# A change to a kernel

A Trainium2 kernel in raw Bass. Each change is traced through the code before it is run; then its result is given, and at the end why.

## The inputs

From the reference program:

~~~python
D_MODEL = 2048
BATCH = 1
SEQ = 256
DEPTH = 1
BRANCH_WIDTH = 1024
N_BRANCHES = 3
BLOCK_Q = 128
NORM_EPS = 1e-6
DA_HEADS = 8
DA_HEAD_DIM = 64
DA_V_DIM = 2 * DA_HEAD_DIM
ML_HEADS = 4
ML_QK_DIM = 128
ML_V_DIM = 256
ML_CONV = 4
ML_CHUNK = 64
ML_QK_WIDTH = 2 * ML_HEADS * ML_QK_DIM
DSA_HEADS = 8
DSA_LATENT = 256
DSA_V_DIM = 128
IDX_HEADS = 16
IDX_DIM = 64
IDX_TOPK_MAX = 256
IN_SPLITS = (
    DA_HEADS * 2 * DA_HEAD_DIM,
    DA_HEADS * 2 * DA_HEAD_DIM,
    DA_HEADS * DA_V_DIM,
    BRANCH_WIDTH,
    ML_QK_WIDTH,
    ML_HEADS * ML_V_DIM,
    2 * ML_HEADS,
    BRANCH_WIDTH,
    BRANCH_WIDTH,
    DSA_HEADS * DSA_LATENT,
    DSA_LATENT,
    IDX_HEADS * IDX_DIM,
    IDX_DIM,
    IDX_HEADS,
    BRANCH_WIDTH,
    N_BRANCHES * D_MODEL,
)
N_IN = sum(IN_SPLITS)
kernel_name = "hybrid_diffattn_mlstm_dsa_gated"
_drawn_inputs = setup_inputs
def setup_inputs(seed: int = 0) -> dict:
    key = jax.random.key(seed)
    ks = jax.random.split(key, 16)
    nrm = jax.random.normal
    f32 = jnp.float32
    x = nrm(ks[0], (BATCH, SEQ, D_MODEL), f32)
    pre_norm_g = 1.0 + 0.02 * nrm(ks[1], (DEPTH, D_MODEL), f32)
    w_in = nrm(ks[2], (DEPTH, D_MODEL, N_IN), f32) * (D_MODEL ** -0.5)
    da_lambda = 0.1 * nrm(ks[3], (DEPTH, 4, DA_HEAD_DIM), f32)
    da_norm_g = 1.0 + 0.02 * nrm(ks[4], (DEPTH, DA_V_DIM), f32)
    ml_conv_w = nrm(ks[5], (DEPTH, ML_CONV, ML_QK_WIDTH), f32) * (ML_CONV ** -0.5)
    ml_conv_b = 0.02 * nrm(ks[6], (DEPTH, ML_QK_WIDTH), f32)
    base = jnp.stack([jnp.zeros((ML_HEADS,), f32), jnp.linspace(3.0, 6.0, ML_HEADS, dtype=f32)])
    ml_gate_b = base[None] + 0.1 * nrm(ks[7], (DEPTH, 2, ML_HEADS), f32)
    ml_norm_g = 1.0 + 0.02 * nrm(ks[8], (DEPTH, ML_V_DIM), f32)
    dsa_kv_norm_g = 1.0 + 0.02 * nrm(ks[9], (DEPTH, DSA_LATENT), f32)
    dsa_ik_norm_g = 1.0 + 0.02 * nrm(ks[10], (DEPTH, IDX_DIM), f32)
    dsa_w_uv = nrm(ks[11], (DEPTH, DSA_HEADS, DSA_LATENT, DSA_V_DIM), f32) * (DSA_LATENT ** -0.5)
    w_branch = nrm(ks[12], (DEPTH, N_BRANCHES, BRANCH_WIDTH, D_MODEL), f32) * (BRANCH_WIDTH ** -0.5)
    w_out = nrm(ks[13], (DEPTH, D_MODEL, D_MODEL), f32) * (D_MODEL ** -0.5)
    post_norm_g = 1.0 + 0.02 * nrm(ks[14], (DEPTH, D_MODEL), f32)
    return {"x": x, "pre_norm_g": pre_norm_g, "w_in": w_in, "da_lambda": da_lambda,
            "da_norm_g": da_norm_g, "ml_conv_w": ml_conv_w, "ml_conv_b": ml_conv_b,
            "ml_gate_b": ml_gate_b, "ml_norm_g": ml_norm_g, "dsa_kv_norm_g": dsa_kv_norm_g,
            "dsa_ik_norm_g": dsa_ik_norm_g, "dsa_w_uv": dsa_w_uv, "w_branch": w_branch,
            "w_out": w_out, "post_norm_g": post_norm_g}
def setup_inputs(seed=0):
    import zlib
    import numpy as np
    out = dict(_drawn_inputs(seed))
    spreads = {}
    factors = {'da_lambda': 8.0,
     'da_norm_g': 4.81,
     'ml_conv_b': 8.0,
     'ml_norm_g': 7.666,
     'dsa_kv_norm_g': 8.0,
     'dsa_ik_norm_g': 3.815,
     'post_norm_g': 3.942}
    for name, (base, spread) in spreads.items():
        noise = np.random.default_rng([zlib.crc32(name.encode()), seed]).standard_normal(out[name].shape)
        drawn = base * np.exp(spread * noise) if base else spread * noise
        out[name] = __import__('jax').numpy.asarray(drawn.astype(out[name].dtype))
    for name, factor in factors.items():
        out[name] = (out[name] * factor).astype(out[name].dtype)
    return out
~~~

## The kernel

This version passes the check below. Parts that the changes do not touch are left out, as marked.

~~~python
import math
from contextlib import ExitStack
import concourse.bass as bass
from concourse import mybir
F32 = mybir.dt.float32
F32R = mybir.dt.float32r
ALU = mybir.AluOpType
ACT = mybir.ActivationFunctionType
AX = mybir.AxisListType
P = 128
D_MODEL = 2048
SEQ = 256
TILES = SEQ // P
# ... lines 14 to 19 left out
DA_HEADS, DA_DIM, DA_V = 8, 64, 128
ML_HEADS, ML_QK, ML_V, ML_CONV = 4, 128, 256, 4
DSA_HEADS, DSA_LATENT, DSA_V = 8, 256, 128
# ... lines 23 to 36 left out
GROUP = 512
# ... lines 38 to 78 left out
class Steps:
    def __init__(self, engine, sem):
        self.engine, self.sem, self.base, self.k, self.per, self.i = engine, sem, 0, 0, 0, 0
    def enter(self, i, per):
        self.base, self.i, self.per, self.k = self.base + self.k, i, per, 0
    def leave(self, turns):
        assert self.k == self.per, (self.k, self.per)
        self.base, self.k, self.per, self.i = self.base + turns * self.per, 0, 0, 0
    def step(self, instruction):
        self.k += 1
        instruction.then_inc(self.sem, 1)
        self.engine.wait_ge(self.sem, self.i * self.per + (self.base + self.k))
def build(nc, x, pre_norm_g, w_in, da_lambda, da_norm_g, ml_conv_w, ml_conv_b, ml_gate_b, ml_norm_g,
          dsa_kv_norm_g, dsa_ik_norm_g, dsa_w_uv, w_branch, w_out, post_norm_g, out):
    with ExitStack() as ctx:
        def sb(name, shape, dt=F32):
            return ctx.enter_context(nc.sbuf_tensor(name, shape, dt))
        def sem(name):
            return ctx.enter_context(nc.semaphore(name))
        xboth = sb("xboth", [P, KT, 2, SEQ], F32R)
        xhi, xlo = xboth[:, :, 0, :], xboth[:, :, 1, :]
        raw = sb("raw", [P, RING, UNIT_KT, GROUP])
        whi = sb("whi", [P, RING, UNIT_KT, GROUP], F32R)
        wlo = sb("wlo", [P, RING, UNIT_KT, GROUP], F32R)
        area0 = sb("area0", [P, TILES, 4096])
        area1 = sb("area1", [P, TILES, 4096])
        yhi = sb("yhi", [P, YT, SEQ], F32R)
        ylo = sb("ylo", [P, YT, SEQ], F32R)
        chi = sb("chi", [P, 2, SEQ], F32R)
        clo = sb("clo", [P, 2, SEQ], F32R)
        mixed = sb("mixed", [P, TILES, D_MODEL])
        scratch = sb("scratch", [P, 3330])
        small = sb("small", [P, TILES, SMALL])
# ... lines 112 to 118 stand in the diff
        da_g = sb("da_g", [P, DA_V])
        ml_g = sb("ml_g", [P, ML_V])
        kv_g = sb("kv_g", [P, DSA_LATENT])
        ik_g = sb("ik_g", [P, IDX_DIM])
        gate_b = sb("gate_b", [P, 2 * ML_HEADS])
        tiny = sb("tiny", [P, 168])
        ssx, rstdx, half_rstdx = tiny[:, 0:2], tiny[:, 2:4], tiny[:, 154:156]
        sskv, rstdkv = tiny[:, 4:8], tiny[:, 8:12]
        neglam, lam2 = tiny[:, 12:13], tiny[:, 14:16]
        da_negmax_c = tiny[:, 16:20]
        da_sum_c = tiny[:, 20:24]
        da_rsum_c = tiny[:, 24:28]
        acol_h, guard_h = tiny[:, 28:30], tiny[:, 30:32]
        den, rden = tiny[:, 32:34], tiny[:, 34:36]
        dsa_negmax_c, dsa_sum_c, dsa_rsum_c = tiny[:, 36:38], tiny[:, 38:40], tiny[:, 40:42]
        da_ss = tiny[:, 44:60].rearrange("p (h t) -> p h t", t=TILES)
        ml_ss = tiny[:, 60:68].rearrange("p (h t) -> p h t", t=TILES)
        sso, rstdo = tiny[:, 68:76].rearrange("p (t g) -> p t g", t=TILES), tiny[:, 76:78]
        acol = tiny[:, 80:88].rearrange("p (t h) -> p t h", t=TILES)
        guard = tiny[:, 88:96].rearrange("p (t h) -> p t h", t=TILES)
# ... lines 139 to 144 stand in the diff
        sqrt_first = tiny[:, 167:168]
        one = tiny[:, 142:143]
        spare = [tiny[:, 143 + n:144 + n] for n in range(10)]
        def view(base, at, *shape):
            n = 1
            for s in shape:
                n *= s
            flat = base[:, at:at + n]
            if len(shape) == 2:
                return flat.rearrange("p (a b) -> p a b", a=shape[0])
# ... lines 155 to 160 stand in the diff
        da_qk = view(early, 0, 2, TILES, P)
        da_qkT = view(early, 768, 2, SEQ)
        da_s = view(early, 1280, 2, 3 * P)
        da_a = view(early, 2048, 3 * P)
        da_aT = view(early, 2432, 3 * P)
        da_sig = view(early, 2816, TILES, P)
        da_o = view(early, 3072, TILES, P)
        da_sq = view(early, 3328, TILES, P)
        ml_qk = view(early, 0, 2, TILES, P)
        ml_xT = view(early, 512, 2, ML_CONV - 1 + SEQ)
        ml_cT = view(early, 1030, 2, SEQ)
        ml_sT = view(early, 1542, 2, SEQ)
        ml_E = view(early, 2054, 3 * P)
        ml_w = view(early, 2438, 3 * P)
        ml_h = view(early, 2822, TILES, ML_V)
        ml_sq = view(early, 3334, TILES, ML_V)
        c_sb = view(area1[:, 0, :], 0, TILES, DSA_LATENT)
        cT = view(scratch, 0, 2, SEQ)
        ikT = view(scratch, 512, SEQ)
        ml_v = view(scratch, 768, TILES, ML_V + 1)
        ml_to = view(scratch, 1282, TILES, ML_V)
        ml_tz = view(scratch, 1794, TILES, ML_V)
# ... lines 183 to 192 stand in the diff
        prod = view(area1[:, 1, :], 1024, TILES, GROUP)
        room0, room1 = area1[:, 0, 2048:3072], area1[:, 1, 2048:3072]
        iqT = [area0[:, g, 2048:2048 + 4 * SEQ].rearrange("p (j s) -> p j s", j=4) for g in range(2)]
        idx_acc = view(scratch, 2048, 3 * P)
        select = view(scratch, 768, 3 * P)
        idx_relu = view(room1, 0, 2, 3 * P)
        dsa_q = ya_blk[:, :, :]
        dsa_qT = view(scratch, 2432, 2, SEQ)
        dsa_pT = view(room1, 512, 3 * P)
        dsa_s = view(scratch, 1152, 3 * P)
        dsa_sig = view(scratch, 1536, TILES, P)
        yb_T = [view(room0, 0, 4, SEQ), view(scratch, 768, 4, SEQ)]
# ... lines 205 to 210 left out
        stream = [[ctx.enter_context(nc.psum_tensor(f"stream{g}{t}", [P, GROUP], F32)) for t in range(TILES)]
                  for g in range(2)]
        M = [ctx.enter_context(nc.psum_tensor(f"mixer{n}", [P, GROUP], F32)) for n in range(4)]
# ... lines 214 to 233 left out
        masks_ready = sem("masks_ready")
# ... lines 235 to 238 left out
        xhi_ready, xlo_ready = sem("xhi_ready"), sem("xlo_ready")
        lam_sum_ready, lam_exp_ready = sem("lam_sum_ready"), sem("lam_exp_ready")
# ... lines 241 to 247 stand in the diff
        da_scores, da_negmax, da_exp, da_attn = sem("da_scores"), sem("da_negmax"), sem("da_exp"), sem("da_attn")
# ... lines 249 to 255 stand in the diff
        ml_w_ready, ml_num, ml_h_ready, ml_pool = sem("ml_w_ready"), sem("ml_num"), sem("ml_h_ready"), sem("ml_pool")
        ml_toz, ml_gated = sem("ml_toz"), sem("ml_gated")
# ... lines 258 to 282 left out
        def _(sp):
            def load_group(units, part, i, k0, source, col, ahead=False, waited=False):
                for u in range(units):
                    k = k0 + u
                    slot = (part.unit0 + k) % RING
                    if not (waited and u == 0):
                        sp.wait_ge(wlo_ready, part.unit(i, k) - RING + 1 + (ahead and u == units - 1))
# ... lines 290 to 292 left out
            def load_small(u):
                slot = (PS.unit0 + u) % RING
                sp.wait_ge(wlo_ready, PS.unit(0, u) - RING + 1)
# ... lines 296 to 300 left out
            def load_x(n):
                part_of_x = slice(n * X_COLS, (n + 1) * X_COLS)
                sp.dma_start(x_sb[:, :, part_of_x], x_d[:, :, part_of_x]).then_inc(x_landed[n], 16)
            def load_first(u, halves=(slice(None),)):
                if u >= RING:
                    sp.wait_ge(wlo_ready, u - RING + 1)
# ... lines 307 to 324 left out
            sp.dma_start(rows[0:32, :], ml_conv_w[0].rearrange("j (b d) -> (j b) d", d=P)).then_inc(rows_landed, 16)
            sp.dma_start(rows[32:40, :], ml_conv_b[0].rearrange("(b d) -> b d", d=P)).then_inc(rows_landed, 16)
            load_group(FULL_UNITS, PA0, 0, FULL_UNITS, w_in_d, COL_A + GROUP)
            for to, of in ((lam_in[:, :, :].rearrange("p a b -> p (a b)"), da_lambda[0].rearrange("a b -> (a b)")),
                           (da_g[:, :], da_norm_g[0]), (ml_g[:, :], ml_norm_g[0]), (kv_g[:, :], dsa_kv_norm_g[0]),
                           (ik_g[:, :], dsa_ik_norm_g[0]), (gate_b[:, :], ml_gate_b[0].rearrange("a b -> (a b)"))):
                sp.dma_start(to, of.partition_broadcast(P)).then_inc(consts_landed, 16)
# ... lines 332 to 334 left out
                load_group(FULL_UNITS, PA1, 0, g * FULL_UNITS, w_in_d, COL_A + (2 + g) * GROUP)
            with sp.Fori(0, PA.turns) as i:
# ... lines 337 to 342 stand in the diff
                                   i * 2 * GROUP + (col + g * GROUP))
            with sp.Fori(0, 2) as i:
# ... lines 345 to 349 left out
            for b in range(BRANCHES):
                if b == 1:
                    for g in range(2):
                        slot = (PV.unit0 + g) % RING
                        sp.wait_ge(wlo_ready, PV.unit0 + g - RING + 1)
                        for c in range(2):
                            if c == 1:
                                sp.wait_ge(uv_landed, 16 * (g + 1))
                            sp.dma_start(raw[:, slot, c, :].rearrange("p (h v) -> p h v", v=P),
# ... lines 359 to 362 left out
                with sp.Fori(0, PP[b].turns) as i:
                    load_group(FULL_UNITS, PP[b], i, 0, w_in_d, i * GROUP + (COL_GATES + b * D_MODEL), ahead=True)
                    load_group(HALF_UNITS, PP[b], i, FULL_UNITS, w_branch_d[b], i * GROUP, waited=True)
            for i in range(PP[2].turns):
                load_group(FULL_UNITS, PP[2], i, 0, w_in_d, i * GROUP + (COL_GATES + 2 * D_MODEL), ahead=True)
                if i == 0:
                    sp.wait_ge(ylo_ready, 13)
                if i < TILES:
                    sp.dma_start(x_again[:, i, :], x_d[:, i, :]).then_inc(end_landed, 16)
                if i == TILES:
                    sp.dma_start(post_g, post_norm_g[0].partition_broadcast(P)).then_inc(end_landed, 16)
# ... lines 374 to 376 left out
            for t in range(TILES):
                for g in range(ROW_OUT):
                    columns = slice(g * GROUP, (g + 1) * GROUP)
                    sp.wait_ge(y_dve, t * ROW_OUT + g + 1)
                    sp.dma_start(out_d[:, t, columns], out_sb[:, t, columns]).then_inc(stored, 16)
            sp.wait_ge(stored, 16 * TILES * ROW_OUT)
        @block.gpsimd
        def _(pool):
            steps = Steps(pool, pool_step)
            steps.step(nc.gpsimd.memset(ident[:, :], 0.0))
            nc.gpsimd.affine_select(out=ident[:, :], in_=ident[:, :], compare_op=ALU.not_equal, fill=1.0, base=0,
                                    pattern=[[-1, P]], channel_multiplier=1).then_inc(masks_ready, 1)
            steps.step(nc.gpsimd.memset(upper[:, :], 1.0))
            nc.gpsimd.affine_select(out=upper[:, :], in_=upper[:, :], compare_op=ALU.is_ge, fill=0.0, base=0,
                                    pattern=[[1, P]], channel_multiplier=-1).then_inc(masks_ready, 1)
            steps.step(nc.gpsimd.memset(causal[:, :], 0.0))
            for at, n, base in ((0, P, 0), (P, 2 * P, P)):
# ... lines 394 to 403 stand in the diff
                                        ).then_inc(kv_squared, 1)
            def fetch_da(at, n):
                nc.gpsimd.tensor_copy((da_q, da_k, da_v)[n], area0[:, :, bass.ds(at + n * WIDTH, P)]
                                      ).then_inc(da_v_fetched if n == 2 else da_fetched, 1)
            def put_da(at):
                nc.gpsimd.tensor_tensor(da_sq, da_o, da_o, ALU.mult).then_inc(da_pool, 1)
                nc.gpsimd.tensor_copy(area0[:, :, bass.ds(at, P)], da_o).then_inc(da_pool, 1)
# ... lines 411 to 416 left out
            with pool.Fori(0, DA_HEADS - 1) as h:
# ... lines 418 to 422 left out
                fetch_da(h * P + P, 2)
# ... lines 424 to 430 stand in the diff
                for a in range(2):
                    nc.gpsimd.tensor_copy(ml_qk[:, a, :, :], area1[:, :, bass.ds(i * P + a * 512, P)]
                                          ).then_inc(ml_fetched, 1)
                nc.gpsimd.tensor_copy(ml_v[:, :, 0:ML_V], area1[:, :, bass.ds(i * ML_V + WIDTH, ML_V)]
                                      ).then_inc(ml_fetched, 1)
                nc.gpsimd.tensor_copy(conv_h[:, :, :],
                                      conv_cols[:, :, bass.ds(i, 1), :].rearrange("p a h j -> p a (h j)")
                                      ).then_inc(ml_fetched, 1)
                nc.gpsimd.tensor_copy(acol_h, acol[:, :, bass.ds(i, 1)].rearrange("p t h -> p (t h)")
                                      ).then_inc(ml_fetched, 1)
                nc.gpsimd.tensor_copy(guard_h, guard[:, :, bass.ds(i, 1)].rearrange("p t h -> p (t h)")
                                      ).then_inc(ml_fetched, 1)
                pool.wait_ge(ya_ready, TILES * DA_HEADS)
                nc.gpsimd.tensor_copy(ya_blk[:, :, :], area0[:, :, bass.ds(i * 256 + 3 * WIDTH, 256)]
# ... lines 445 to 451 left out
                nc.gpsimd.tensor_copy(area1[:, :, bass.ds(i * ML_V + WIDTH, ML_V)], ml_h).then_inc(ml_pool, 1)
            def fetch_iw(at):
                nc.gpsimd.tensor_copy(iw_pair, small[:, :, bass.ds(at, 2)]).then_inc(iw_fetched, 1)
# ... lines 455 to 466 left out
        def _(act):
# ... lines 468 to 483 left out
            nc.scalar.activation(cols[:, 40:56], M[0][:, 0:KT], ACT.Copy).then_inc(cols_ready, 1)
# ... lines 485 to 528 left out
            for g in range(2):
                for u in range(FULL_UNITS):
                    round_unit(PA1, 0, g * FULL_UNITS + u)
                    if g == 0 and u == 1:
# ... lines 533 to 535 left out
                        nc.scalar.activation(forget_t, forget_t, ACT.Exp).then_inc(row_act, 1)
                    if g == 0 and u == 2:
                        act.wait_ge(row_act, 1)
                        nc.scalar.activation(forget_t, forget_t, ACT.Ln, bias=one).then_inc(row_act, 1)
# ... lines 540 to 543 left out
            with act.Fori(0, PA.turns) as i:
                for g in range(2):
                    for u in range(FULL_UNITS):
                        round_unit(PA, i, g * FULL_UNITS + u)
# ... lines 548 to 559 stand in the diff
                    for u in range(FULL_UNITS):
                        round_unit(PB, i, s * FULL_UNITS + u)
                        if u == 1:
                            nc.scalar.activation(da_sig, area0[:, :, bass.ds(h * P + 3 * WIDTH, P)], ACT.Tanh,
# ... lines 564 to 572 left out
                        if u == 6:
                            act.wait_ge(da_aT_psum, h + 1)
# ... lines 575 to 590 stand in the diff
                for v in range(2 * FULL_UNITS):
                    round_unit(PC, i, v)
                    if v == 1:
                        act.wait_ge(ml_T_psum, i + 1)
                        nc.scalar.activation(ml_xT[:, :, ML_CONV - 1:], M[0][:, :].rearrange("p (a s) -> p a s", a=2),
                                             ACT.Copy).then_inc(ml_xT_ready, 1)
# ... lines 597 to 601 left out
                    if v == 11:
                        act.wait_ge(ml_gated, i + 1)
                        nc.scalar.activation(ml_to, area1[:, :, bass.ds(i * ML_V + 2 * WIDTH, ML_V)], ACT.Tanh,
                                             scale=0.5).then_inc(ml_toz, 1)
                        nc.scalar.activation(ml_tz, area1[:, :, bass.ds(i * ML_V + 3 * WIDTH, ML_V)], ACT.Tanh,
                                             scale=0.5).then_inc(ml_toz, 1)
                    if v == 3:
                        act.wait_ge(ya_psum, i + 1)
                        nc.scalar.activation(yhi[:, bass.ds(i * 2, 2), :],
                                             M[2][:, :].rearrange("p (k s) -> p k s", k=2), ACT.Copy
                                             ).then_inc(yhi_ready, 1)
                    if take and v in (FULL_UNITS - 1, 2 * FULL_UNITS - 1):
                        g = v // FULL_UNITS
                        take_group(PC, i, (g + 1) * FULL_UNITS, (PC.group0 + g) % 2,
                                   [area0[:, t, bass.ds(i * 2 * GROUP + g * GROUP, GROUP)] for t in range(TILES)])
# ... lines 617 to 628 left out
            with act.Fori(0, IDX_TURNS) as i:
                for v in range(PAIR_UNITS):
# ... lines 631 to 633 left out
                    if u == 2:
                        act.wait_ge(yb_ready, ML_HEADS * TILES)
# ... lines 636 to 642 left out
            nc.scalar.activation(chi[:, :, :], cT, ACT.Copy).then_inc(chi_ready, 1)
# ... lines 644 to 648 left out
            def round_y(n, turned, blocks=range(4)):
                for b in blocks:
                    act.wait_ge(y_turned, 4 * n + b + 1)
                    nc.scalar.activation(yhi[:, 2 * b:2 * b + 2, :], turned[b // 2][:, 2 * (b % 2):2 * (b % 2) + 2, :],
                                         ACT.Copy).then_inc(yhi_ready, 1)
            act.wait_ge(units_done, PV.unit0)
            round_y(0, yb_T)
            for g in range(2):
                round_unit(PV, 0, g)
                act.wait_ge(units_done, PV.unit0 + g + 1)
                for t in range(TILES):
                    nc.scalar.activation(dsa_v[:, t, g * GROUP:(g + 1) * GROUP], stream[(PV.group0 + g) % 2][t][:, :],
                                         ACT.Copy).then_inc(v_taken, 1)
            with act.Fori(0, PP[1].turns) as i:
                for v in range(PAIR_UNITS):
# ... lines 664 to 675 left out
                    if u == 3:
                        act.wait_ge(dsa_pT_psum, h + 1)
                        nc.scalar.activation(dsa_pT, M[2][:, 0:3 * P], ACT.Copy).then_inc(dsa_pT_ready, 1)
# ... lines 679 to 682 left out
            def merged_high(b):
# ... lines 684 to 689 left out
                nc.scalar.activation(xhi[:, 2 * b:2 * b + 2, :], turned, ACT.Copy).then_inc(merged_hi, 1)
            for i in range(PP[2].turns - 1):
                for v in range(PAIR_UNITS):
                    round_unit(PP[2], i, v)
                    if i == 0 and v == 0:
                        act.wait_ge(y_psum, 1)
                        nc.scalar.activation(yhi[:, 6:8, :], M[3][:, :].rearrange("p (k s) -> p k s", k=2),
                                             ACT.Copy).then_inc(yhi_ready, 1)
# ... lines 698 to 729 left out
        def _(dve):
            steps = Steps(dve, dve_step)
            def turn_block(to, of, n):
                p, c = n // 4, n % 4
                return nc.vector.transpose(to[c * 32:(c + 1) * 32, :, :, p * 32:(p + 1) * 32],
                                           of[p * 32:(p + 1) * 32, :, :, c * 32:(c + 1) * 32])
            def split_unit(part, i, k):
                n = k + AHEAD
                slot = (part.unit0 + n) % RING
                width = unit_width(part, n)
                dve.wait_ge(whi_ready, part.unit(i, n) + 1)
                nc.vector.tensor_tensor(wlo[:, slot, :, 0:width], raw[:, slot, :, 0:width],
                                        whi[:, slot, :, 0:width].bitcast(F32), ALU.subtract).then_inc(wlo_ready, 1)
            nc.vector.memset(spare[0], 0.0).then_inc(banks_free, 4)
            nc.vector.memset(spare[1], 0.0).then_inc(da_o_out, 1)
            nc.vector.memset(spare[2], 0.0).then_inc(ml_h_ready, 2)
            nc.vector.memset(spare[3], 0.0).then_inc(ml_gated, 1)
            nc.vector.memset(spare[4], 0.0).then_inc(ylo_ready, 1)
# ... lines 748 to 752 left out
            def x_low(k):
                dve.wait_ge(xhi_ready, k + 1)
                nc.vector.scalar_tensor_tensor(xlo[:, k, :], x_bank(k)[:, (k % 2) * SEQ:(k % 2 + 1) * SEQ],
                                               cols[:, 40 + k:41 + k], xhi[:, k, :].bitcast(F32),
                                               ALU.mult, ALU.subtract).then_inc(xlo_ready, 1)
            def split_half(u, j):
                dve.wait_ge(whi_ready if j else half_whi, u + 1)
                nc.vector.tensor_tensor(wlo[:, u, j, :], raw[:, u, j, :], whi[:, u, j, :].bitcast(F32),
                                        ALU.subtract).then_inc(wlo_ready if j else half_wlo, 1)
# ... lines 762 to 787 left out
            for v in range(2 * FULL_UNITS):
# ... lines 789 to 812 left out
                if v == 3:
                    dve.wait_ge(lam_exp_ready, 1)
                    steps.step(nc.vector.tensor_tensor(neglam, lam2[:, 1:2], lam2[:, 0:1], ALU.subtract))
                    steps.step(nc.vector.tensor_scalar(neglam, neglam, LAM_INIT, None, ALU.subtract))
# ... lines 817 to 821 left out
                    dve.wait_ge(row_act, 2)
                    nc.vector.scalar_tensor_tensor(gate_in[:, :, ML_HEADS:], gate_in[:, :, ML_HEADS:], 0.0, forget_t,
                                                   ALU.min, ALU.subtract).then_inc(kv_normed, 1)
                if v == 4:
                    dve.wait_ge(kv_std_ready, 1)
                    steps.step(nc.vector.reciprocal(rstdkv, rstdkv))
                    for t in range(TILES):
                        nc.vector.scalar_tensor_tensor(c_sb[:, t, :], small[:, t, KV0:KV0 + DSA_LATENT],
                                                       rstdkv[:, t:t + 1], kv_g[:, :], ALU.mult, ALU.mult
                                                       ).then_inc(kv_normed, 1)
                        for n in range(2):
                            nc.vector.scalar_tensor_tensor(ik2[:, t, n * IDX_DIM:(n + 1) * IDX_DIM],
                                                           small[:, t, IK0:IK0 + IDX_DIM], rstdkv[:, 2 + t:3 + t],
                                                           ik_g[:, :], ALU.mult, ALU.mult).then_inc(kv_normed, 1)
            def turn_qk(h, blocks):
                dve.wait_ge(da_fetched, 2 * h + 2)
                for n in blocks:
# ... lines 839 to 864 stand in the diff
                            dve.wait_ge(da_tz, h + 1)
                            z = area0[:, :, bass.ds(h * P + 3 * WIDTH, P)]
# ... lines 867 to 889 left out
                        if u == 7:
# ... lines 891 to 894 left out
                            steps.step(nc.vector.tensor_reduce(da_ss[:, bass.ds(h, 1), :].rearrange("p h t -> p (h t)"),
# ... lines 896 to 901 left out
            for h in range(DA_HEADS):
                for t in range(TILES):
                    z = area0[:, t, 3 * WIDTH + h * P:3 * WIDTH + (h + 1) * P]
                    nc.vector.scalar_tensor_tensor(z, area0[:, t, h * P:(h + 1) * P], da_ss[:, h, t:t + 1], z,
                                                   ALU.mult, ALU.mult).then_inc(ya_ready, 1)
# ... lines 907 to 913 stand in the diff
                        dve.wait_ge(iq_block, 3 * g + j + 1)
                    else:
# ... lines 916 to 919 left out
            def mlstm_turn(i, take):
                for v in range(2 * FULL_UNITS):
# ... lines 922 to 939 left out
                    if v == 3:
                        nc.vector.tensor_scalar(ml_E[:, 0:SEQ], ml_negM[:, bass.ds(i, 1), :].rearrange("p h s -> p (h s)"),
# ... lines 942 to 1002 left out
            dve.wait_ge(yb_ready, ML_HEADS * TILES)
# ... lines 1004 to 1044 left out
            nc.vector.tensor_tensor(clo[:, :, :], cT, chi[:, :, :].bitcast(F32), ALU.subtract).then_inc(clo_ready, 1)
# ... lines 1046 to 1081 left out
            def split_y(n, turned, blocks=range(4)):
                for b in blocks:
                    of = (turned[b // 2][:, 2 * (b % 2):2 * (b % 2) + 2, :] if turned else
# ... lines 1085 to 1157 left out
            def merged_low(b):
# ... lines 1159 to 1161 left out
                nc.vector.tensor_tensor(xlo[:, 2 * b:2 * b + 2, :], turned,
                                        xhi[:, 2 * b:2 * b + 2, :].bitcast(F32), ALU.subtract).then_inc(merged_lo, 1)
# ... lines 1164 to 1193 left out
            for t in range(TILES):
# ... lines 1195 to 1199 left out
                for g in range(ROW_OUT):
                    to = out_sb[:, t, g * GROUP:(g + 1) * GROUP]
# ... lines 1202 to 1205 left out
        def _(pe):
            def multiply(part, i, k, u, units, bank_pair, left_hi, left_lo, width=GROUP, tiles=range(TILES)):
# ... lines 1208 to 1211 left out
                for j in range(UNIT_KT):
# ... lines 1213 to 1217 left out
                    for t in tiles:
                        to = stream[bank_pair][t][:, 0:width]
# ... lines 1220 to 1230 left out
            pe.wait_ge(masks_ready, 1)
# ... lines 1232 to 1236 left out
            nc.tensor.transpose(M[0][:, 0:KT], rows_g[:, :], ident[0:KT, 0:KT]).then_inc(cols_turned, 1)
            keep_busy(5)
            def turn_x(b):
# ... lines 1240 to 1244 left out
                for j in range(2):
                    for t in range(TILES):
                        kt = 2 * b + j
                        last = nc.tensor.transpose(x_bank(kt)[:, j * SEQ + t * P:j * SEQ + (t + 1) * P],
                                                   x_sb[:, t, kt * P:(kt + 1) * P], ident[:, :])
# ... lines 1250 to 1269 left out
            with pe.Fori(0, PA.turns) as i:
                for g in range(2):
                    open_banks(PA, i, g)
                    for u in range(FULL_UNITS):
# ... lines 1274 to 1293 stand in the diff
                    open_banks(PB, i, s)
# ... lines 1295 to 1301 stand in the diff
                                d = slice(c * DA_DIM, (c + 1) * DA_DIM)
                                nc.tensor.matmul(M[1 + c][:, 0:P], da_qkT[d, 0, 0:P], da_qkT[d, 1, 0:P],
# ... lines 1304 to 1307 left out
                        if u == 6:
                            pe.wait_ge(da_attn, h * 2 + 2)
                            for b in range(3):
                                last = nc.tensor.transpose(M[3][:, b * P:(b + 1) * P], da_a[:, b * P:(b + 1) * P],
                                                           ident[:, :])
                            last.then_inc(da_aT_psum, 1)
                        if u == 7:
# ... lines 1315 to 1317 left out
                            nc.tensor.matmul(M[0][:, 0:P], da_aT[:, 0:P], da_v[:, 0, :], start=True, stop=True)
                            for t in range(TILES):
# ... lines 1320 to 1335 stand in the diff
                pe.wait_ge(wlo_ready, PC.unit(IQ_TURN, v) + 1)
                for j in blocks:
# ... lines 1338 to 1361 left out
            def mlstm_turn(i):
                for v in range(2 * FULL_UNITS):
# ... lines 1364 to 1375 left out
                    if v == 1:
                        pe.wait_ge(ml_fetched, i * 6 + 2)
                        for a in range(2):
                            for t in range(TILES):
                                last = nc.tensor.transpose(M[0][:, a * SEQ + t * P:a * SEQ + (t + 1) * P],
                                                           ml_qk[:, a, t, :], ident[:, :])
# ... lines 1382 to 1388 stand in the diff
                                last = nc.tensor.transpose(M[2][:, j * SEQ + t * P:j * SEQ + (t + 1) * P],
                                                           ya_blk[:, t, j * P:(j + 1) * P], ident[:, :])
# ... lines 1391 to 1421 left out
            pe.wait_ge(ml_h_ready, 2 + TILES * ML_HEADS)
# ... lines 1423 to 1551 left out
~~~

## The check

Each version is built for the chip and then run in the instruction-level simulator with its race detector on. The run must end, and the outputs must be finite and agree with the reference within bounds. A version can fail by a data race, a semaphore race, a deadlock, NaN or inf, wrong values, a read of memory that it has not written, or a refusal by the build. The simulator fills memory that was never written with NaN and refuses most reads of bytes that still belong to an earlier tile.

## Change 1, to the kernel above

~~~diff
--- before.py
+++ after.py
@@ -112,7 +112,6 @@
         ident = sb("ident", [P, P])
         causal = sb("causal", [P, 3 * P])
         upper = sb("upper", [P, P])
-        selrow = sb("selrow", [ML_HEADS, ML_HEADS, P])
         rows = sb("rows", [40, P])
         cols = sb("cols", [P, 56])
         lam_in = sb("lam_in", [P, 4, DA_DIM])
@@ -139,6 +138,7 @@
         iw_pair = tiny[:, 96:100].rearrange("p (t e) -> p t e", t=TILES)
         top8 = tiny[:, 100:116].rearrange("p (t e) -> p t e", t=TILES)
         gate_in = tiny[:, 116:132].rearrange("p (t e) -> p t e", t=TILES)
+        gate_wide = bass.AP(tiny, 116, [[168, P], [ML_HEADS, 2], [2 * ML_HEADS, TILES], [1, 32]])
         forget_t = tiny[:, 156:164].rearrange("p (t h) -> p t h", t=TILES)
         conv_h = tiny[:, 132:142].rearrange("p (a j) -> p a j", a=2)
         wait_carrier = tiny[:, 166:167]
@@ -155,6 +155,7 @@
             if len(shape) == 3:
                 return flat.rearrange("p (a b c) -> p a b c", a=shape[0], b=shape[1])
             return flat
+        ya_blk = sb("ya_blk", [P, TILES, 256])
         early = mixed[:, :, :].rearrange("p t n -> p (t n)")
         x_sb = mixed
         da_q, da_k, da_v = (view(early, 256 * n, TILES, P) for n in range(3))
@@ -183,10 +184,12 @@
         ml_negM = view(scratch, 2306, ML_HEADS, SEQ)
         row_a, row_b, row_c, row_negM = (scratch[0:ML_HEADS, 1282 + SEQ * n:1282 + SEQ * (n + 1)] for n in range(4))
         row_one = scratch[0:ML_HEADS, 768:768 + SEQ]
+        gate_rows = view(early, 3584, 2, SEQ)
+        rows_T = view(ya_blk[:, 1, :], 0, 2, TILES, 32)
+        rows_d = nc.dram_tensor("gate_rows", (ML_HEADS, SEQ), F32, kind="Internal").ap()
         kv_sq = view(area1[:, 1, :], 0, TILES, DSA_LATENT)
         ik_sq = view(area1[:, 1, :], 512, TILES, IDX_DIM)
         ik2 = view(area1[:, 0, :], 512, TILES, 2 * IDX_DIM)
-        ya_blk = sb("ya_blk", [P, TILES, 256])
         rows_g = ya_blk[0:KT, 0, 0:P]
         dsa_v = view(area1[:, 0, :], 0, TILES, WIDTH)
         sig = view(area1[:, 1, :], 0, TILES, GROUP)
@@ -241,7 +244,7 @@
         kv_squared = sem("kv_squared")
         kv_ms_ready, kv_std_ready, kv_normed = sem("kv_ms_ready"), sem("kv_std_ready"), sem("kv_normed")
         conv_turned = sem("conv_turned")
-        prep_turned, prep_copied = sem("prep_turned"), sem("prep_copied")
+        prep_turned = sem("prep_turned")
         row_ready, row_act = sem("row_ready"), sem("row_act")
         da_v_fetched = sem("da_v_fetched")
         da_fetched, da_turned = sem("da_fetched"), sem("da_turned")
@@ -249,7 +252,8 @@
         da_aT_psum, da_aT_ready, da_av, da_o_out = sem("da_aT_psum"), sem("da_aT_ready"), sem("da_av"), sem("da_o_out")
         da_tz, da_pool = sem("da_tz"), sem("da_pool")
         da_ms, da_std, ya_ready = sem("da_ms"), sem("da_std"), sem("ya_ready")
-        rows_turned, rows_copied = sem("rows_turned"), sem("rows_copied")
+        rows_stored, rows_spread = sem("rows_stored"), sem("rows_spread")
+        rows_squared, cols_spread = sem("rows_squared"), sem("cols_spread")
         ml_fetched, ml_T_psum, ml_xT_ready = sem("ml_fetched"), sem("ml_T_psum"), sem("ml_xT_ready")
         ml_conv, ml_ts, ml_cT_ready = sem("ml_conv"), sem("ml_ts"), sem("ml_cT_ready")
         ml_arg, ml_exp, ml_E_ready, ml_scores = sem("ml_arg"), sem("ml_exp"), sem("ml_E_ready"), sem("ml_scores")
@@ -337,6 +341,11 @@
                 for g in range(2):
                     load_group(FULL_UNITS, PA, i, g * FULL_UNITS, w_in_d, i * 2 * GROUP + (COL_A + (4 + g) * GROUP))
             for turn0, col in ((0, COL_ML_QKV), (2, COL_ML_OZ)):
+                if turn0 == 2:
+                    sp.wait_ge(rows_stored, 16)
+                    for h in range(ML_HEADS):
+                        sp.dma_start(ml_negM[:, h, :], rows_d[h, :].partition_broadcast(P)
+                                     ).then_inc(rows_spread, 16)
                 with sp.Fori(0, 2) as i:
                     for g in range(2):
                         load_group(FULL_UNITS, PB, i, (2 * turn0 + g) * FULL_UNITS, w_in_d,
@@ -394,10 +403,6 @@
                 nc.gpsimd.affine_select(out=causal[:, at:at + n], in_=causal[:, at:at + n], compare_op=ALU.is_ge,
                                         fill=MASKED, base=base, pattern=[[-1, n]], channel_multiplier=1
                                         ).then_inc(masks_ready, 1)
-            steps.step(nc.gpsimd.memset(selrow[:, :, :], 0.0))
-            nc.gpsimd.affine_select(out=selrow[:, :, :], in_=selrow[:, :, :], compare_op=ALU.not_equal, fill=1.0,
-                                    base=0, pattern=[[-1, ML_HEADS], [0, P]], channel_multiplier=1
-                                    ).then_inc(masks_ready, 1)
             pool.wait_ge(banks_free, 4 + 2 * PA1.group0)
             for to, at, n in ((kv_sq, KV0, DSA_LATENT), (ik_sq, IK0, IDX_DIM)):
                 nc.gpsimd.tensor_tensor(to, small[:, :, at:at + n], small[:, :, at:at + n], ALU.mult
@@ -424,7 +429,8 @@
             pool.wait_ge(da_o_out, DA_HEADS + 1)
             put_da((DA_HEADS - 1) * P)
             pool.wait_ge(banks_free, 4 + 2 * PC.group0)
-            pool.wait_ge(rows_copied, 4)
+            pool.wait_ge(rows_spread, 16 * ML_HEADS)
+            pool.wait_ge(cols_spread, 2)
             conv_cols = cols[:, 0:40].rearrange("p (j a h) -> p a h j", a=2, h=ML_HEADS)
             with pool.Fori(0, PC.turns) as i:
                 pool.wait_ge(units_done, PC.unit(i, 0))
@@ -548,12 +554,9 @@
                     take_da(PA, i, g, 2)
             act.wait_ge(conv_turned, 1)
             nc.scalar.activation(cols[:, 0:40], M[3][:, 0:40], ACT.Copy).then_inc(cols_ready, 1)
-            act.wait_ge(prep_turned, 1)
-            nc.scalar.activation(cT, M[0][:, :].rearrange("p (c s) -> p c s", c=2), ACT.Copy).then_inc(prep_copied, 1)
-            act.wait_ge(prep_turned, 2)
-            nc.scalar.activation(ikT, M[1][:, 0:SEQ], ACT.Copy).then_inc(prep_copied, 1)
             act.wait_ge(row_ready, 2)
             nc.scalar.activation(row_c, row_c, ACT.Exp, scale=-1.0).then_inc(row_act, 1)
+            nc.scalar.dma_start(rows_d, row_negM).then_inc(rows_stored, 16)
             with act.Fori(0, PB.turns) as i:
                 for s in range(2):
                     h = i * 2 + s
@@ -575,16 +578,6 @@
                             nc.scalar.activation(da_aT, M[3][:, 0:3 * P], ACT.Copy).then_inc(da_aT_ready, 1)
                     take_group(PB, i, (s + 1) * FULL_UNITS, (PB.group0 + s) % 2,
                                [area1[:, t, bass.ds(i * 2 * GROUP + s * GROUP, GROUP)] for t in range(TILES)])
-            for n in range(2):
-                act.wait_ge(rows_turned, n + 1)
-                nc.scalar.activation(ml_negM[:, 2 * n:2 * n + 2, :],
-                                     M[n + 1][:, :].rearrange("p (h s) -> p h s", h=2), ACT.Copy
-                                     ).then_inc(rows_copied, 1)
-            act.wait_ge(rows_turned, 3)
-            nc.scalar.activation(acol, M[3][:, 0:8].rearrange("p (t h) -> p t h", t=TILES), ACT.Copy
-                                 ).then_inc(rows_copied, 1)
-            nc.scalar.activation(guard, M[3][:, 8:16].rearrange("p (t h) -> p t h", t=TILES), ACT.Copy
-                                 ).then_inc(rows_copied, 1)
             act.wait_ge(da_ms, 1)
             nc.scalar.activation(da_ss, da_ss, ACT.Sqrt).then_inc(da_std, 1)
             def mlstm_turn(i, take):
@@ -839,26 +832,55 @@
                     last = turn_block(da_qkT.rearrange("p n (t s) -> p n t s", t=TILES), da_qk, n)
                 if n == 15:
                     last.then_inc(da_turned, 1)
+            def turn_prep(n):
+                if n == 0:
+                    dve.wait_ge(kv_normed, 7)
+                p, c = n // 4, n % 4
+                to, of = slice(c * 32, (c + 1) * 32), slice(p * 32, (p + 1) * 32)
+                turn_block(cT.rearrange("p c (t s) -> p c t s", t=TILES),
+                           c_sb.rearrange("p t (c d) -> p c t d", d=P), n)
+                last = nc.vector.transpose(ikT.rearrange("p (t s) -> p t s", t=TILES)[to, :, of], ik2[of, :, to])
+                if c < 2:
+                    last = nc.vector.transpose(
+                        gate_rows[0:32, c, :].rearrange("p (t s) -> p t s", t=TILES)[:, :, of],
+                        gate_wide[of, c, :, :])
+                if n == 15:
+                    last.then_inc(prep_turned, 1)
             for i in range(PA.turns):
                 for k in range(2 * FULL_UNITS):
                     split_unit(PA, i, k)
+                    if i == 0:
+                        turn_prep(k)
                     if i == 1 and k < 8:
                         turn_qk(0, range(2 * k, 2 * k + 2))
-            dve.wait_ge(prep_turned, 3)
+            dve.wait_ge(prep_turned, 1)
+            nc.vector.memset(scratch[0:32, 1282:1282 + 4 * SEQ], 0.0)
             steps.step(nc.vector.memset(row_one, 1.0))
-            steps.step(nc.vector.tensor_tensor_scan(row_c, row_one, M[2][0:ML_HEADS, SEQ:2 * SEQ], 0.0, ALU.mult,
+            steps.step(nc.vector.tensor_tensor_scan(row_c, row_one, gate_rows[0:ML_HEADS, 1, :], 0.0, ALU.mult,
                                                     ALU.add))
-            steps.step(nc.vector.tensor_tensor(row_a, M[2][0:ML_HEADS, 0:SEQ], row_c, ALU.subtract))
+            steps.step(nc.vector.tensor_tensor(row_a, gate_rows[0:ML_HEADS, 0, :], row_c, ALU.subtract))
             steps.step(nc.vector.tensor_tensor_scan(row_b, row_a, row_a, 0.0, ALU.max, ALU.max))
             steps.step(nc.vector.tensor_scalar(row_negM, row_b, -1.0, None, ALU.mult))
             nc.vector.tensor_tensor(row_c, row_c, row_b, ALU.add).then_inc(row_ready, 1)
-            dve.wait_ge(masks_ready, 5)
+            dve.wait_ge(masks_ready, 4)
             for i in range(PB.turns):
                 steps.enter(0, 2 * 8)
                 for s in range(2):
                     h = i * 2 + s
                     for u in range(FULL_UNITS):
                         split_unit(PB, i, s * FULL_UNITS + u)
+                        if u == 1 and h == DA_HEADS - 1:
+                            dve.wait_ge(row_act, 3)
+                            for n, at in enumerate((1282, 1282 + 2 * SEQ)):
+                                rows_in = scratch[0:32, at:at + SEQ].rearrange("p (t s) -> p t s", t=TILES)
+                                for p in range(4):
+                                    last = nc.vector.transpose(rows_T[p * 32:(p + 1) * 32, n, :, :],
+                                                               rows_in[:, :, p * 32:(p + 1) * 32])
+                            last.then_inc(rows_squared, 1)
+                        if u == 3 and h == DA_HEADS - 1:
+                            dve.wait_ge(rows_squared, 1)
+                            for n, to in enumerate((acol, guard)):
+                                nc.vector.tensor_copy(to, rows_T[:, n, :, 0:ML_HEADS]).then_inc(cols_spread, 1)
                         if u in (3, 5, 6) and h < DA_HEADS - 1:
                             turn_qk(h + 1, {3: range(6), 5: range(6, 11), 6: range(11, 16)}[u])
                         if u == 1:
@@ -907,7 +929,7 @@
             dve.wait_ge(ya_ready, TILES * DA_HEADS)
             nc.vector.memset(ml_xT[:, :, 0:ML_CONV - 1], 0.0)
             steps.step(nc.vector.memset(ml_v[:, :, ML_V:ML_V + 1], 1.0))
-            dve.wait_ge(rows_copied, 4)
+            dve.wait_ge(rows_spread, 16 * ML_HEADS)
             def take_iq(g):
                 for j in range(4):
                     if j < 3:
@@ -1274,20 +1296,6 @@
                         multiply(PA, i, g * FULL_UNITS + u, u, FULL_UNITS, (PA.group0 + g) % 2, xhi, xlo)
             pe.wait_ge(rows_landed, 2 * 16)
             nc.tensor.transpose(M[3][:, 0:40], rows[:, :], ident[0:40, 0:40]).then_inc(conv_turned, 1)
-            pe.wait_ge(kv_normed, 7)
-            for c in range(2):
-                for t in range(TILES):
-                    last = nc.tensor.transpose(M[0][:, c * SEQ + t * P:c * SEQ + (t + 1) * P],
-                                               c_sb[:, t, c * P:(c + 1) * P], ident[:, :])
-            last.then_inc(prep_turned, 1)
-            for t in range(TILES):
-                last = nc.tensor.transpose(M[1][:, t * P:(t + 1) * P], ik2[:, t, :], ident[:, :])
-            last.then_inc(prep_turned, 1)
-            for e in range(2):
-                for t in range(TILES):
-                    last = nc.tensor.transpose(M[2][0:ML_HEADS, e * SEQ + t * P:e * SEQ + (t + 1) * P],
-                                               gate_in[:, t, e * ML_HEADS:(e + 1) * ML_HEADS], ident[:, :])
-            last.then_inc(prep_turned, 1)
             with pe.Fori(0, PB.turns) as i:
                 for s in range(2):
                     h = i * 2 + s
@@ -1295,7 +1303,6 @@
                     for u in range(FULL_UNITS):
                         multiply(PB, i, s * FULL_UNITS + u, u, FULL_UNITS, (PB.group0 + s) % 2, xhi, xlo)
                         if u == 2:
-                            pe.wait_ge(prep_copied, 2)
                             pe.wait_ge(da_turned, h + 1)
                             pe.wait_ge(row_act, 3)
                             for c in range(2):
@@ -1320,16 +1327,6 @@
                                 last = nc.tensor.matmul(M[0][:, P:2 * P], da_aT[:, (1 + t) * P:(2 + t) * P],
                                                         da_v[:, t, :], start=(t == 0), stop=(t == 1))
                             last.then_inc(da_av, 1)
-            for n in range(2):
-                for e in range(2):
-                    last = nc.tensor.matmul(M[n + 1][:, e * SEQ:(e + 1) * SEQ], selrow[:, 2 * n + e, :], row_negM,
-                                            start=True, stop=True)
-                last.then_inc(rows_turned, 1)
-            for n, row in enumerate((row_a, row_c)):
-                for t in range(TILES):
-                    last = nc.tensor.transpose(M[3][:, 8 * n + ML_HEADS * t:8 * n + ML_HEADS * (t + 1)],
-                                               row[:, t * P:(t + 1) * P], ident[0:ML_HEADS, 0:ML_HEADS])
-            last.then_inc(rows_turned, 1)
             def project_iq(v, blocks):
                 g, u = v // FULL_UNITS, v % FULL_UNITS
                 slot = (PC.unit0 + v) % RING
@@ -1382,7 +1379,6 @@
                         last.then_inc(ml_T_psum, 1)
                     if v == 3:
                         pe.wait_ge(ya_fetched, i + 1)
-                        pe.wait_ge(rows_copied, 4)
                         pe.wait_ge(ml_h_ready, i * 2 + 2)
                         for j in range(2):
                             for t in range(TILES):
~~~

### Trace

1. The hunks, in order.
- `selrow` is removed; `gate_wide`, a hand-built pattern on `tiny` at offset 116, is added.
- `ya_blk` is allocated earlier. New names: `gate_rows` (`early` 3584..4095), `rows_T` (in `ya_blk[:, 1, :]`), `rows_d` (DRAM).
- Semaphores `prep_copied`, `rows_turned`, `rows_copied` go; `rows_stored`, `rows_spread`, `rows_squared`, `cols_spread` come.
- SP: four broadcast DMAs from `rows_d` to `ml_negM`.
- Pool: the `selrow` build goes with one `masks_ready` increment; the wait moves to `rows_spread` and `cols_spread`.
- ACT: the copies into `cT`, `ikT`, `ml_negM`, `acol`, `guard` go; a DMA from `row_negM` to `rows_d` is added.
- DVE: `turn_prep` is added; a memset of `scratch[0:32, 1282:2306]`; scans read `gate_rows`; `rows_T` transposes and copies; two waits change.
- PE: the prep transposes, the row matmuls and three waits go.

2. Does `gate_wide` stay inside `tiny` and read written bytes? The shape is [P, 2, 2, 32], with offset 116 + 4c + 8t + 0..31. The four windows are 116..147, 120..151, 124..155 and 128..159. The highest column, 159, is below 168, and dim 0 steps one row of 168, so the pattern is in bounds. Only the first four columns of each window are wanted; they match `gate_in[:, t, 4c:4c+4]`. The other 28 columns run into other names.

3. Who writes those columns before `turn_prep`?
- 116..131 is `gate_in`, covered by `kv_normed`.
- 132..141 is `conv_h`. Its printed writer is `nc.gpsimd.tensor_copy(conv_h[:, :, :], conv_cols...)` inside Pool's `Fori(0, PC.turns)`. In the new version that loop stands behind `cols_spread`, which DVE raises in PB, after `turn_prep`. No other name in the printed list covers 132..141, and no printed line clears `tiny`.
- 142 is `one`, already used as the `Ln` bias in PA1.
- 143..147 are `spare[0..4]`, set by printed memsets. Any writers of `spare[5..9]` (148..152) are left out.
- 153 lies between `spare[9]` and `half_rstdx` (154:156) and carries no name. The windows (c=0, t=1) and (c=1, t=1) include it.
- 156..159 is `forget_t`, last written by ACT's `Ln` and ordered by `dve.wait_ge(row_act, 2)`.

So the first gate transpose, n=0 (p=0, c=0), reads `tiny[0:32]` columns 116..147 and 124..155, which include 132..141 and 153. These bytes have never been written at that point, on any schedule. This is a read of unwritten memory.

4. Where does that content go? `gate_rows[0:32, c, :]` receives the transposed windows: partition j holds column 116 + 4c + 8t + j. Partitions 0..3 hold true gates. For c=0, t=0, partitions 16..25 hold the NaN fill from 132..141. The scans read `gate_rows[0:ML_HEADS, ...]` only, and a transpose moves values without mixing them. The NaN therefore cannot reach an output; the fault is the read itself. The author cleared the analogous padding for `rows_T` with `memset(scratch[0:32, 1282:1282 + 4 * SEQ], 0.0)`, and `gate_wide` has no such line.

5. Are the spares ordered against this read? `memset(spare[0], 0.0).then_inc(banks_free, 4)` and its neighbours are DVE writes with no self-wait. The Trainium skill, "VectorE: DVE Perf Modes", warns that a same-engine read after write needs a semaphore. DVE runs `steps.step` waits at `v == 3` and `v == 4` on later instructions, and its queue is strict FIFO, which orders these early memsets before `turn_prep`.

6. `kv_normed` reaches 1 + 2 × (1 + 2) = 7, the constant PE used. `dve.wait_ge(kv_normed, 7)` at n=0 covers `c_sb`, `ik2` and `gate_in`. `turn_prep(k)` runs for k in `range(2 * FULL_UNITS)`; the loops use `u == 7` and `v == 11`, which fits 16 trips, so n=15 occurs and `prep_turned` reaches 1. At n=15, c=3, so `last` is the `ikT` transpose, and the gate transposes (last at n=13) precede it in the FIFO queue. The block mapping is right: `to[c*32.., c2, t, p*32..]` takes `of[p*32.., c2, t, c*32..]`, matching the old PE layout.

7. Do the new destinations overwrite live data? `gate_rows` is `early` 3584..4095, above `da_sq` (3328..3583). It aliases `x_sb[:, 1, 1536:2048]`, read by PE's `turn_x`; DVE's `x_low` reads the banks those transposes fill, and it runs before PA. `ml_sq` (3334..3845) overlaps it, but only in the PC phase, after the scans. Any users of `scratch[0:768]` before PA would stand in left-out lines.

8. The new memset and the scans. The memset has no increment; the next line, `steps.step(memset(row_one, 1.0))`, waits on a later instruction of the same FIFO queue before the scan writes `row_c`. Operands `row_one` and `gate_rows[0:4]` are both SBUF and start at partition 0, so the start partitions agree.

9. The DRAM round trip. `nc.scalar.dma_start(rows_d, row_negM)` follows `act.wait_ge(row_ready, 2)`. `row_negM` is written by a stepped instruction before `then_inc(row_ready, 1)`, so that wait covers it, provided the first `row_ready` increment (left out) comes earlier. SP waits `rows_stored` 16, a single DMA, before reading `rows_d`. The four spreads share `rows_spread`, and both waiters ask for the full 64. `ml_to` later overwrites `row_negM`'s region; ACT waits `ml_gated`, whose seed is 1, and the lines that tie it further are partly left out. SP's wait stands before the second PB loop, and ACT issues the store before its PB loop, so no cycle forms.

10. `rows_T` is 128 columns of `ya_blk[:, 1, :]`; `rows_g` lies in tile 0. At h=7, u=1, `dve.wait_ge(row_act, 3)` covers ACT's `Exp` on `row_c`; 1282 is `row_a` and 1794 is `row_c`. At u=3, `rows_squared` orders the copies into `acol` and `guard`. Pool writes `ya_blk` only after `cols_spread` 2. DVE reads `acol_h`, which Pool fetches after that wait.

11. Removed waits. `masks_ready` now totals 1 + 1 + 2 = 4, matching the new wait. `prep_copied` guarded M[0] and M[1] against ACT's copies, which are gone; M[2] is no longer read by the scans. `rows_copied` guarded M[1..3] for PE, and those readers are gone. It also implied that PE's PB work had ended; the Pool and DVE lines that may have leaned on it are partly left out, and DVE still waits on `da_av` results for `ya_ready`. M[3]'s `cols` copy precedes `row_act` 3 on ACT, which PE still waits for.

12. Weighing. The one fault certain on every schedule is step 3: the first `gate_wide` transpose reads `conv_h` columns and column 153 before anything writes them, in PA turn 0, earlier than every other new access. The NaN stays in unused partitions, so a simulator that only fills NaN would let the run end correctly; a check on unwritten reads stops it there. A builder refusal of the wide transposes is not shown by any printed line. The forecast is a failure by a read of unwritten memory.

Verdict before the run: it reads memory that it has not written, or goes out of bounds (chance of passing: 33 in 100).

### Result

The version read memory that it had not written, or went out of bounds.

~~~text
RuntimeError: Attempt to read data for sbuf tensor tiny (id: 30) accessed memory that's partially uninitialized
~~~

## Trying a fix

Step 3 found this fault: the message's `tiny`, partially uninitialized, is `gate_wide` reading unwritten columns 132..141 and 153. A repair that keeps the 32×32 VectorE transposes must supply written padding. A separate zeroed buffer holding copied gates also avoids the columns whose writers are left out.

~~~diff
--- before.py
+++ after.py
@@ -139,5 +139,5 @@
         top8 = tiny[:, 100:116].rearrange("p (t e) -> p t e", t=TILES)
         gate_in = tiny[:, 116:132].rearrange("p (t e) -> p t e", t=TILES)
-        gate_wide = bass.AP(tiny, 116, [[168, P], [ML_HEADS, 2], [2 * ML_HEADS, TILES], [1, 32]])
+        gate_wide = sb("gate_wide", [P, 2, TILES, 32])
         forget_t = tiny[:, 156:164].rearrange("p (t h) -> p t h", t=TILES)
         conv_h = tiny[:, 132:142].rearrange("p (a j) -> p a j", a=2)
@@ -836,4 +836,7 @@
                 if n == 0:
                     dve.wait_ge(kv_normed, 7)
+                    steps.step(nc.vector.memset(gate_wide[:, :, :, :], 0.0))
+                    steps.step(nc.vector.tensor_copy(gate_wide[:, :, :, 0:ML_HEADS],
+                                                     gate_in.rearrange("p t (c h) -> p c t h", c=2)))
                 p, c = n // 4, n % 4
                 to, of = slice(c * 32, (c + 1) * 32), slice(p * 32, (p + 1) * 32)
~~~

Every transpose of `gate_wide` now reads a buffer fully cleared and then filled from `gate_in`, each write followed by a step wait. The 512 bytes per partition fit in the 2 KiB that `selrow` gave up. The two new steps are carried by `base` and `k`. The remaining risk is a hidden race in the reused `scratch` or `early` regions, or in the DRAM round trip; left-out lines keep that open. Chance of passing: 66 in 100.

The patched version passed the check.

The run confirms that no unwritten byte of `tiny` is read any more and that no other failure shows; the patched version was not run on a chip. The patch cures the fault: `gate_wide` is wholly written before its first transpose. It costs 512 bytes per partition and two stepped VectorE instructions at `turn_prep(0)`. The memset could also stand ahead of the `kv_normed` wait, since only the copy needs `gate_in`.

## Why change 1 failed

The deciding rule is the check's: a VectorE transpose's operand that is partly unwritten is refused, whether or not those elements are used later. `conv_h` gets its printed write only behind `pool.wait_ge(cols_spread, 2)`, which VectorE raises after `turn_prep`. Before the change nothing read past the gates: TensorE transposed `gate_in[:, t, e * ML_HEADS:(e + 1) * ML_HEADS]`, inside columns 116..131, behind `kv_normed` 7. The message names `tiny` and no column; that 132..141 and 153 are unwritten is read from the printed lines.

By the code, the unwritten columns 132..141 and 153 land in `gate_rows` partitions 4..25 and 29, while the scans read `gate_rows[0:ML_HEADS, ...]`, so only the checker objects; on a chip this is not run.

The trace in hindsight. Step 3 decided it. Four side statements are inexact or false, and none of them changes the verdict. Step 2 says that the other 28 columns of each window run into other names; for three of the windows some of them still belong to `gate_in`, and column 153 has no name. Step 1 counts two changed VectorE waits; three change, on `prep_turned`, `masks_ready` and `rows_copied`. Step 9 says that `ml_to` overwrites the region of `row_negM` (2050..2305); `ml_to` is 1282..1793, and it is `ml_tz` (1794..2305) that covers it, behind the same `ml_gated` wait. Step 12 calls the gate read earlier than every other new access; `turn_prep(0)` issues the `cT` and `ikT` transposes first.

Step 12's doubt is settled: the simulator refuses the read itself. The patched version settles that the build accepts the VectorE transposes and that the simulator finds no race in what steps 6 to 11 describe; the read of the spares in step 5 is gone from it. For columns 148..152 and `half_rstdx` (154..155) step 3 gives no writer; the patched version no longer reads them here.

Steps 3, 6 (`FULL_UNITS`), 7, 9, 10 (the readers of `acol_h`) and 11 rested in part on left-out lines. Steps 5, 6, 8 and 11 rested on the order within one engine's queue; for VectorE, the Trainium skill, "VectorE: DVE Perf Modes", states that a semaphore, one intervening VectorE instruction or forced strict ordering each removed the stale reads that were measured.

To carry over. When an operand is widened, as here to fill a 32×32 VectorE transpose block, list every column the wider pattern covers and find a writer for each before the first read, including unnamed gaps and names first written in a later phase.
